# A change to a kernel

A Trainium2 kernel in raw Bass. Each change is traced through the code before it is run; then its result is given, and at the end why.

## The inputs

From the reference program:

~~~python
D_MODEL = 1024
BATCH = 1
SEQ = 128
DEPTH = 1
DEC_BATCH = 1
DEC_SEQ = 512
PAST_LEN = 128
GRID_W = 64
HEAD_DIM = 64
N_Q_HEADS = 8
N_KV_HEADS = 2
GQA_GROUP = N_Q_HEADS // N_KV_HEADS
D_ATTN = N_Q_HEADS * HEAD_DIM
D_KV = N_KV_HEADS * HEAD_DIM
RWKV_HEAD = 64
N_RWKV_HEADS = 8
D_RWKV = N_RWKV_HEADS * RWKV_HEAD
DECAY_LORA = 32
AAA_LORA = 32
GATE_LORA = 96
D_RWKV_IN = 3 * D_RWKV + 2 * DECAY_LORA + 2 * AAA_LORA + GATE_LORA
D_IN = D_ATTN + 2 * D_KV + D_RWKV_IN
D_MIX = D_ATTN + D_RWKV
RWKV_SPLITS = [D_RWKV, 2 * D_RWKV, 3 * D_RWKV, 3 * D_RWKV + 2 * DECAY_LORA, 3 * D_RWKV + 2 * DECAY_LORA + 2 * AAA_LORA]
N_GROUPS = 4
EXPERTS_PER_GROUP = 4
N_EXPERTS = N_GROUPS * EXPERTS_PER_GROUP
TOP_K_FINE = 2
D_EXPERT = 512
Q_BLOCK = 128
ROPE_THETA = 10000.0
NORM_EPS = 1e-6
GN_EPS = 64e-5
DECAY_SCALE = 0.6065306597
kernel_name = 'hymba_gqa_rwkv7_hmoe_diffusion_step'
~~~

The reference program's inputs, by name, type and shape:

~~~text
x_prompt: float32 [1, 128, 1024]
x_sample: float32 [1, 512, 1024]
cache_k: float32 [1, 1, 128, 2, 64]
cache_v: float32 [1, 1, 128, 2, 64]
state_rwkv: float32 [1, 1, 2, 8, 64, 64]
c: float32 [1, 1024]
c_ctx: float32 [1024]
w_mod: float32 [1, 1024, 6144]
b_mod: float32 [1, 6144]
norm1_g: float32 [1, 1024]
norm2_g: float32 [1, 1024]
w_in: float32 [1, 1024, 2528]
mu_shift: float32 [1, 2, 1760]
q_norm_g: float32 [1, 64]
k_norm_g: float32 [1, 64]
w0: float32 [1, 2, 512]
w_lora_up: float32 [1, 2, 32, 512]
a0: float32 [1, 2, 512]
a_lora_up: float32 [1, 2, 32, 512]
g_lora_up: float32 [1, 96, 512]
k_k: float32 [1, 512]
k_a: float32 [1, 512]
r_k: float32 [1, 8, 64]
ln_x_g: float32 [1, 512]
ln_x_b: float32 [1, 512]
w_out: float32 [1, 1024, 1024]
router_c: float32 [1, 1024, 4]
router_c_b: float32 [1, 4]
router_f: float32 [1, 1024, 16]
router_f_b: float32 [1, 16]
exp_gate: float32 [1, 16, 1024, 512]
exp_up: float32 [1, 16, 1024, 512]
exp_down: float32 [1, 16, 512, 1024]
~~~

## The kernel

This version passes the check below. Parts that the changes do not touch are left out, as marked.

~~~python
from contextlib import ExitStack
import numpy as np
import concourse.bass as bass
from concourse import mybir
F32 = mybir.dt.float32
I32 = mybir.dt.int32
ACT = mybir.ActivationFunctionType
ALU = mybir.AluOpType
AX = mybir.AxisListType
P = 128
D = 1024
KT = D // P
# ... lines 13 to 21 left out
D_RWKV = 512
# ... lines 23 to 29 left out
NG, EPG, NE = 4, 4, 16
FE = 512
QROWS = 32
CAPQ = (4, 3, 5, 2, 2, 4, 2, 2, 4, 3, 3, 3, 3, 4, 2, 2)
FIXED = (1, 0)
STORED = sum(CAPQ) // 4 - 1
# ... lines 36 to 64 left out
    half, pos = q // C, q % C
# ... lines 66 to 120 left out
def build(nc, x_prompt, x_sample, cache_k, cache_v, state_rwkv, c, c_ctx, w_mod, b_mod, norm1_g, norm2_g, w_in,
# ... lines 122 to 125 left out
    with ctx:
# ... lines 127 to 133 left out
        ps = ctx.enter_context(nc.psum_tensor("ps", [P, 8, 512], F32))
        def view(at, *shape):
            n = int(np.prod(shape))
            assert at + n <= 53000, (at, n)
            v = arena[:, at:at + n]
            if len(shape) == 1:
                return v
            names = "abcdef"[:len(shape)]
            return v.rearrange("p (%s) -> p %s" % (" ".join(names), " ".join(names)), **dict(zip(names, shape)))
# ... lines 143 to 166 left out
        LORA_AT = top[0]
# ... lines 168 to 186 left out
        CB = top[0]
# ... lines 188 to 193 left out
        xg_d = nc.dram_tensor("gathered_tokens", (SPARE_ROW + P, D), F32, kind="Internal").ap()
        yg_d = nc.dram_tensor("expert_outputs", (NR * P, D), F32, kind="Internal").ap()
        mod_d = nc.dram_tensor("mod_scratch", (2, 4 * D), F32, kind="Internal").ap()
        MIX_SUMS_END = R + 4 * T + T + PAST + 8 * NC4 * T + 2 * NTT * D_RWKV + 24 * P + T + 120
        at = R
        xs = view(at, NTT, D); at += NTT * D
        w_low = view(at, KT, LORA_IN + GATE_LORA)
        small_at = at + 3300; at += 4 * D
# ... lines 202 to 206 left out
        htmp = view(at, 2, D); at += 2 * D
# ... lines 208 to 243 left out
        def landed(what):
            return 16 * turn_in_slot[what]
# ... lines 246 to 270 left out
        ksq = view(R + NTT * D + 640, NC4, T)
# ... lines 272 to 276 left out
        qn = view(R + NTT * D, NTT, 640)
        sq = qn
        hss, hrs = view(R + NTT * D + 3200, NTT, 10), view(R + NTT * D + 3250, NTT, 10)
# ... lines 280 to 420 left out
        with nc.Block() as block:
            @block.sync
            def _(sp):
# ... lines 424 to 426 left out
                for n, (what, slot) in enumerate(order1):
                    src, w = chunk_of(what)
                    if held_by[what]:
# ... lines 430 to 432 left out
                        elif kind == "qkv":
                            sp.wait_ge(qkv_mm, 2 * NTT)
                        elif kind == "rw":
# ... lines 436 to 442 left out
                    for e in ZERO_BEHIND.get(n, ()):
# ... lines 444 to 482 left out
            def _(act):
# ... lines 484 to 486 left out
                act.dma_start(brows[0:2 * KT, :], b_mod[0, 0:2 * D].rearrange("(k p) -> k p", p=P)).then_inc(ld_bg, 16)
# ... lines 488 to 589 left out
            def _(dve):
                ch = Chain(dve, dve1)
                dve.memset(rstd, 1.0).then_inc(ones_set, 1)
                def scaled(tt):
                    one = slice(tt, tt + 1)
                    dve.wait_ge(act1, tt + 1)
                    dve.tensor_scalar(ssq[:, one], ssq[:, one], 1.0 / D, EPS, ALU.mult, ALU.add).then_inc(var_ok, 1)
# ... lines 597 to 752 left out
            def _(pe):
                def four_columns(bank, what, row=0, first=True, last=True):
                    pe.wait_ge(ld_ring[slot_of(what)], landed(what))
# ... lines 756 to 773 left out
                def q_project(tt, half):
# ... lines 775 to 778 left out
                    if tt == 0:
                        pe.wait_ge(ld_ring[slot_of(("qkv", half))], landed(("qkv", half)))
# ... lines 781 to 818 left out
                pe.wait_ge(ld_ring[slot_of(("rw", 3))], landed(("rw", 3)))
# ... lines 820 to 855 left out
                def beside_last(k):
# ... lines 857 to 860 left out
                    for tt in VALUES_BESIDE.get(k, ()):
# ... lines 862 to 884 left out
                for n, e in list(enumerate(E_ORDER))[N_LOW:]:
                    what = ("rw", e // 4)
                    if n in (2, 6, 10):
                        pe.wait_ge(ld_ring[slot_of(what)], landed(what))
# ... lines 889 to 903 left out
                    for J in MOD2_AT.get(n, ()):
                        mod2(J)
            @block.sync
            def _(sp):
# ... lines 908 to 911 left out
                sp.dma_start(yg_d[STORED * P:, :].rearrange("p (h n) -> p h n", n=512),
# ... lines 913 to 1154 left out
            def _(dve):
# ... lines 1156 to 1167 left out
                def product(n, k):
# ... lines 1169 to 1175 left out
                    elif k == 1:
                        dve.tensor_tensor(K__, K__, by_chunk(rws[:, 4 + c4, :]), ALU.mult).then_inc(bk_ok, 1)
                    elif k == 2:
# ... lines 1179 to 1188 left out
                    elif k == 3:
                        dve.tensor_tensor(B__, B__, ei, ALU.mult)
                    elif k == 4:
# ... lines 1192 to 1320 left out
        shift2, gate1, gain2 = (view(CHM + n * CHUNK, 2, D) for n in (8, NCH, NCH + 2))
# ... lines 1322 to 1338 left out
        with nc.Block() as block:
            @block.sync
            def _(sp):
                assert steps_until(1, 0, 2) <= 2 and steps_until(0, 0, 4) <= 4
                assert steps_until(1, 7, NCH) <= 6 and steps_until(1, 4, 7) <= 8
                for s in range(2, STEPS):
# ... lines 1345 to 1348 left out
                    for k, done in enumerate((d1_mm, l5_mm, d2_mm)):
# ... lines 1350 to 1356 left out
                        elif s in (4, 5):
# ... lines 1358 to 1393 left out
            def _(pe):
# ... lines 1395 to 1435 left out
                def right_sides(s):
                    S, u = state_in(s), UV[s % 2]
                    for z in range(2):
# ... lines 1439 to 1441 left out
                        elif s:
# ... lines 1443 to 1683 left out
                                dve.tensor_tensor(by_head(S1), by_head(S1), pc_, ALU.mult).then_inc(s_ok[z], 1)
                            else:
                                dve.tensor_tensor(by_head(S1), by_head(sn), pc_, ALU.mult).then_inc(s_ok[z], 1)
                    for z in range(2):
                        if visited(z, s):
                            q = token_half(z, s)
                            ya = rows(ytok, q)[:, chunk_at(z, s) // 2]
                            dve.wait_ge(y_mm, s + 1)
                            dve.wait_ge(y_ok[1 - z], last_step(1 - z, chunk_at(z, s)) + 1)
                            dve.tensor_tensor(ya, ya, rows(ps, q)[:, BY, :].rearrange("q (h n) -> q h n", n=C), ALU.add).then_inc(y_ok[z], 1)
        HALF = NC4 * T
        rwT, yn = view(CB, NC4, T), view(CB + HALF, NCH, NC4, C)
        catT = [attnX, rwT]
        WOUT = CHM
        h2 = [view(P + D, D), view(P, D), view(CB + HALF + 2 * D, D), view(CB + HALF + D, D), view(CB + HALF, D)]
        XS = 53000 - NTT * D
        xs2 = view(XS, NTT, D)
        gate2 = view(XS - 2 * D, 2, D)
        RING, PIECE = XS - 2 * D - 9 * KT * FE, KT * FE
        h2T = view(CB + HALF + 3 * D, 2, 4, P)
        def h2T_of(tt, k4):
            return h2T[:, tt % 2] if k4 else rwT[:, :, tt * P:(tt + 1) * P]
        assert YACC + NCH * NC4 * C <= XS - 2 * D and RING >= CB + HALF
        wg = [view(RING + j * PIECE, KT, FE) for j in (1, 8, 5)]
        wu = [view(RING + j * PIECE, KT, FE) for j in (2, 3, 6)]
# ... lines 1709 to 1714 stand in the diff
            w = exp_gate[0, e] if isinstance(e, int) else exp_gate[0][bass.ds(e, 1)].squeeze(0)
            return w.rearrange("(p k) n -> p k n", p=P)
        def up_of(e):
            w = exp_up[0, e] if isinstance(e, int) else exp_up[0][bass.ds(e, 1)].squeeze(0)
            return w.rearrange("(p k) n -> p k n", p=P)
        def down_of(e):
            w = exp_down[0, e] if isinstance(e, int) else exp_down[0][bass.ds(e, 1)].squeeze(0)
            return w.rearrange("(p k) n -> p k n", p=P)
        def landed(n):
            return 16 * (n // 3 + 1)
        def expert_at(eng, n):
            return eng.value_load(plan_i[0:1, n:n + 1], min_val=0, max_val=NE - 1)
        def row_at(eng, n):
            return eng.value_load(plan_i[0:1, NE + n:NE + n + 1], min_val=0, max_val=(NE - 1) * T)
        xg = [view(P, D), view(CB + D, D)]
        SEGS = [[(0, 0, 0, 2), (1, 2, 0, 2)], [(0, 0, 2, CAPQ[0] - 2), (1, CAPQ[0] - 2, 2, CAPQ[1] - 2)]] + [[] for _ in range(NR - 2)]
        for n in range(len(FIXED), NE):
            at, to = sum(CAPQ[:n]), sum(CAPQ[:n + 1])
            for r in range(at // 4, (to - 1) // 4 + 1):
                lo, hi = max(at, 4 * r), min(to, 4 * r + 4)
                SEGS[r].append((n, lo - 4 * r, lo - at, hi - lo))
        assert all(sum(nq for _, _, _, nq in one) == 4 for one in SEGS)
        FIRST_ROUND = [min(r for r in range(NR) if n in [i for i, _, _, _ in SEGS[r]]) for n in range(NE)]
        LAST_ROUND = [max(r for r in range(NR) if n in [i for i, _, _, _ in SEGS[r]]) for n in range(NE)]
        def load_rows(eng, r):
            for n, c0, q0, nq in SEGS[r]:
                if n < len(FIXED):
                    src = xg_d[FIXED[n] * T + QROWS * q0:FIXED[n] * T + QROWS * (q0 + nq), :]
                else:
                    src = xg_d[bass.ds(row_at(eng, n) + QROWS * q0, QROWS * nq), :]
                eng.dma_start(xg[r % 2][QROWS * c0:QROWS * (c0 + nq)], src).then_inc(ld_first, 16)
        def rows_landed(r):
            return 16 * sum(len(one) for one in SEGS[:r + 1]) if r < 2 else 16 * (r // 2)
        lv = [LORA_AT]
        def small_view(*shape):
            v = view(lv[0], *shape)
            lv[0] += int(np.prod(shape))
            assert lv[0] <= LORA_AT + 4 * D_RWKV
# ... lines 1753 to 1771 left out
        part_logits = view(P + 2 * D, 2, P)
        assert P + 2 * D + 2 * P <= _CONST["ones"][0]
# ... lines 1774 to 1784 left out
        scattered.append(sem("scattered_2"))
        parts_ok = act5
        ld_cols, rw_ok, base_mm, x2a_ok, h2c_ok = sem("ld_mod_columns"), sem("route_w_ok"), sem("base_mm"), sem("x2_half_ok"), sem("turned_half_ok")
        attn_read, row_ok = sem("attn_read"), sem("row_numbers_ok")
        BATCHES = ((0, 3), (3, 4), (4, NTT))
        RANK_PLACE = ((0, 64), (1, 128), (5, 0))
        def logit_bank(tt):
            return (0, 0, 1, 1, 5)[tt]
        def part_at(tt):
            return 2 * P + (tt % 2) * P
        yo, hid, xgT, sg, hidT = view(CB, D), view(CB + 2 * D, FE), view(P + D, KT, P), view(P + 2 * D, FE), view(LORA_AT + 4 * D_RWKV, 4, P)
        assert CB + 2 * D + FE <= RING and P + 2 * D + FE <= _CONST["prio"][0] and lv[0] <= LORA_AT + 4 * D_RWKV
        (xgT_mm, xgT_ok, g6_mm, u6_mm, sg_ok, hsg_ok, hid_ok, hT6_mm, hT6_ok, y6_mm, yo_ok) = (sem(n) for n in (
            "xgT_mm", "xgT_ok", "gate_mm", "up_mm", "sig6_ok", "gsig_ok", "hid_ok", "hidT_mm", "hidT_ok", "down_mm",
            "yo_ok"))
        over_ok = sem("over_ok")
        (o_rows, o_gate, o_up, o_down, o_xt, o_xo, o_gm, o_um, o_sg, o_hs, o_hid, o_ht, o_ho, o_ym, o_ya, o_yv) = (sem(n) for n in (
            "o_rows", "o_gate_w", "o_up_w", "o_down_w", "o_turned", "o_turn_ok", "o_gate_mm", "o_up_mm", "o_sig", "o_gsig", "o_hid",
            "o_hid_mm", "o_hidT", "o_down_mm", "o_y_act", "o_y_dve"))
        GA, UP, XT0, HT, Y0 = 0, 1, 2, 4, 5
        OSLOT = 2
        assert LAST_ROUND[NE - 3] == STORED - 1 and NE % 3 == 1 and STORED % 2 and FIRST_ROUND[NE - 2] == STORED
        iota = view(LORA_AT - P, P)
        early_ok, ld_iota, m7_ok, oh_mm, oh_ok, f_mm, y7, st7 = (sem(n) for n in (
            "early_rows_ok", "ld_iota", "weights_by_row", "weights_turned", "weights_by_slot", "final_mm", "y7", "st7"))
# ... lines 1810 to 1817 stand in the diff
        def y_rows(r):
            return xg[1] if r == STORED - 1 else y_last if r == STORED else yo
        def hid_turned(r):
            return hidT_next if r == STORED - 1 else hidT
        by_row = [sq.rearrange("p a b -> p (a b)")[:, 0:P], sq.rearrange("p a b -> p (a b)")[:, P:],
                  sq2.rearrange("p a b -> p (a b)")[:, 0:P], sq2.rearrange("p a b -> p (a b)")[:, P:]]
        one_choice = view(CB + 2 * D + FE, P)
        slot_a, slot_b = view(LORA_AT + 5 * D_RWKV, P), xg[0][:, 0:512].rearrange("p (c t) -> p c t", t=P)
        assert CB + 2 * D + FE + P <= RING and KT * (NG + NE) + NG + NE + 2 * NTT + 2 * NC4 * NCH >= 2 * P
        rel = small_view(2, 2, NTT)
        ORDER7 = [(tt, half) for half in range(2) for tt in (1, 2, 3, 0, 4)]
        BANKS7 = (0, 1, 2, 3, 4, 7)
        BATCH_IN, BATCHES7 = {9: 0, 10: 1}, ((0, 1, 2, 3), (4,))
        def by_slot(tt):
            return slot_b[:, tt] if tt < 4 else slot_a
        def down_bank(r):
            return XT0 if r == STORED - 1 else Y0
        o_by_slot, o_by_row = flat0[:, 0:NTT * P].rearrange("p (t s) -> p t s", s=P), flat0[:, D:D + NTT * P].rearrange("p (t s) -> p t s", s=P)
        o_scaled = flat0[:, 2 * D:3 * D]
        def halves7(v):
            return v.rearrange("p (h n) -> p h n", h=2)
        def tiles_of(r):
            if len(SEGS[r]) == 1:
                return [(0, P, SEGS[r][0][0])]
            w = 64 if all(nq == 2 for _, _, _, nq in SEGS[r]) else 32
# ... lines 1843 to 1845 left out
        with nc.Block() as block:
            @block.sync
            def _(sp):
# ... lines 1849 to 1852 left out
                for a, i in enumerate((2, 1)):
                    for cc in range(2):
                        sp.dma_start(mod_cols[:, a, cc, :], mod_d[cc, D * i:D * (i + 1)].rearrange("(k p) -> p k", p=P),
                                     allow_slow_non_contiguous=True).then_inc(ld_cols, 16)
                for i, dst, done in ((2, gain2, ld_m2), (1, shift2, ld_m2), (3, gate2, ld_g2b)):
                    for cc in range(2):
                        sp.dma_start(dst[:, cc, :], mod_d[cc, D * i:D * (i + 1)].partition_broadcast(P)).then_inc(done, 16)
                sp.dma_start(wu[0], exp_up[0, FIXED[0]].rearrange("(p k) n -> p k n", p=P)).then_inc(ld_u[0], 16)
                sp.wait_ge(cat_ok, NTT)
                for n in range(2):
                    sp.dma_start(wg[n], gate_of(FIXED[n])).then_inc(ld_g[n], 16)
                sp.wait_ge(scattered[0], 96)
                sp.wait_ge(scattered[1], 32)
                load_rows(sp, 0)
                sp.wait_ge(mix_mm, 2 * NTT)
                sp.dma_start(wu[1], up_of(FIXED[1])).then_inc(ld_u[1], 16)
                sp.wait_ge(attn_read, 1)
                sp.dma_start(wd[0], down_of(FIXED[0])).then_inc(ld_d[0], 16)
                sp.wait_ge(h2_ok, NTT)
                sp.wait_ge(table_ok, 1)
                sp.wait_ge(scattered[2], 32)
                load_rows(sp, 1)
                e = expert_at(sp, 2)
                sp.dma_start(wg[2], gate_of(e)).then_inc(ld_g[2], 16)
                sp.dma_start(wu[2], up_of(e)).then_inc(ld_u[2], 16)
                sp.dma_start(wd[1], down_of(FIXED[1])).then_inc(ld_d[1], 16)
                sp.dma_start(wd[2], down_of(e)).then_inc(ld_d[2], 16)
                sp.dma_start(iota, consts[:, NCONST + 8 * C:]).then_inc(ld_iota, 16)
                order = sorted((3 * FIRST_ROUND[n] + (0, 1, 5)[k], n, k) for n in range(3, NE) for k in range(3))
                for _, n, k in order:
                    r = LAST_ROUND[n - 3]
                    e = expert_at(sp, n)
                    if k == 0:
                        sp.wait_ge(g6_mm, r + 1)
                        sp.dma_start(wg[n % 3], gate_of(e)).then_inc(ld_g[n % 3], 16)
                    elif k == 1:
# ... lines 1889 to 1896 stand in the diff
                for n, (tt, half) in enumerate(ORDER7):
                    sp.wait_ge(y7, n + 1)
                    store(tt, half)
                sp.wait_ge(over_ok, 1)
                more = n_over(sp)
                with sp.If(more > 0):
                    sp.wait_ge(y6_mm, NR + 1)
                    sp.wait_ge(st7, 32 * NTT)
                    with sp.Fori(0, NOV) as j:
                        with sp.If(j < more):
                            e = sp.value_load(over_i[0:1, bass.ds(j + 1, 1)], min_val=0, max_val=NE - 1)
                            sp.wait_ge(o_gm, j + 1)
                            sp.dma_start(wg[OSLOT], gate_of(e)).then_inc(o_gate, 16)
                            sp.wait_ge(o_um, j + 1)
                            sp.dma_start(wu[OSLOT], up_of(e)).then_inc(o_up, 16)
                            sp.wait_ge(o_ym, j + 1)
                            sp.dma_start(wd[OSLOT], down_of(e)).then_inc(o_down, 16)
                    sp.wait_ge(o_end, 1)
                    for tt, half in ORDER7:
                        store(tt, half)
                    sp.wait_ge(st7, 64 * NTT)
                sp.wait_ge(st7, 32 * NTT)
            @block.gpsimd
            def _(pool):
                for b, (t0, t1) in enumerate(BATCHES):
                    pool.wait_ge(slot_ok, b + 1)
                    for tt in range(t0, t1):
                        for r in range(2):
                            pool.indirect_dma_start(
                                out=xg_d, out_offset=bass.IndirectOffsetOnAxis(ap=slot_i[:, r * NTT + tt:r * NTT + tt + 1], axis=0),
                                in_=h2[tt], in_offset=None).then_inc(scattered[b], 16)
                pool.wait_ge(scattered[2], 32)
                pool.wait_ge(row_ok, 1)
                pool.wait_ge(ld_u[2], landed(2))
                for r in range(2, NR):
                    pool.wait_ge(xgT_mm, r - 1)
                    pool.indirect_dma_start(
                        out=xg[r % 2], out_offset=None, in_=xg_d,
                        in_offset=bass.IndirectOffsetOnAxis(ap=row_i[:, r:r + 1], axis=0)).then_inc(ld_xg[r % 2], 16)
                pool.wait_ge(early_ok, 1)
                pool.wait_ge(y_st, 16 * STORED)
                for tt in (1, 2, 3, 0, 4):
                    for r, dst in enumerate((yA, yB)):
                        pool.indirect_dma_start(
                            out=dst[tt], out_offset=None, in_=yg_d,
                            in_offset=bass.IndirectOffsetOnAxis(ap=back_i[:, r * NTT + tt:r * NTT + tt + 1], axis=0)).then_inc(got[tt], 16)
            @block.scalar
            def _(act):
# ... lines 1945 to 1985 left out
                def sigmoid(r):
                    act.wait_ge(g6_mm, r + 1)
                    act.activation(sg, ps[:, GA, :], ACT.Sigmoid).then_inc(sg_ok, 1)
                def x_out(r):
                    act.wait_ge(xgT_mm, r + 1)
                    act.activation(xgT, ps[:, XT0:XT0 + 2, :].rearrange("p b (k t) -> p (b k) t", t=P), ACT.Copy).then_inc(xgT_ok, 1)
# ... lines 1992 to 1997 left out
                def h_out(r):
                    act.wait_ge(hT6_mm, r + 1)
                    act.activation(hid_turned(r), ps[:, HT, :].rearrange("p (k t) -> p k t", t=P), ACT.Copy).then_inc(hT6_ok, 1)
                def y_store(r):
                    act.wait_ge(yo_ok, r + 1)
                    act.dma_start(yg_d[r * P:(r + 1) * P, :], y_rows(r)).then_inc(y_st, 16)
                sum_squares(0)
                sum_squares(1)
                x2_turned(0)
                sum_squares(2)
                logits_out(0)
                x2_turned(1)
                logits_out(1)
                x2_turned(2)
                logits_out(2)
                half_squares(3, 0)
                x2_turned(3, (0,))
                half_squares(3, 1)
                x2_turned(3, (1,))
                root_square(3)
                logits_out(3)
                half_squares(4, 0)
                x2_turned(4, (0,))
                half_squares(4, 1)
                x_out(0)
                root_square(4)
                logits_out(4)
                sigmoid(0)
# ... lines 2026 to 2033 stand in the diff
                        x_out(r + 1)
                    if r < STORED - 1:
                        y_store(r - 1)
                    h_out(r)
                    if r == STORED - 1:
                        y_store(r - 1)
                    if r in BATCH_IN:
                        oh_out(BATCH_IN[r])
                    if r == STORED - 1:
                        y_store(r)
                act.wait_ge(over_ok, 1)
                more = n_over(act)
                with act.If(more > 0):
                    act.wait_ge(y7, 2 * NTT)
                    with act.Fori(0, NOV) as j:
                        with act.If(j < more):
                            row = act.value_load(over_i[0:1, bass.ds(j + 1 + NOV, 1)], min_val=0, max_val=SPARE_ROW)
                            act.dma_start(xg[0], xg_d[bass.ds(row, P), :]).then_inc(o_rows, 16)
                            act.wait_ge(o_xt, j + 1)
                            act.activation(xgT, ps[:, XT0:XT0 + 2, :].rearrange("p b (k t) -> p (b k) t", t=P), ACT.Copy).then_inc(o_xo, 1)
                            act.wait_ge(o_gm, j + 2)
                            act.activation(sg, ps[:, GA, :], ACT.Sigmoid).then_inc(o_sg, 1)
                            act.wait_ge(o_ht, j + 1)
                            act.activation(hidT, ps[:, HT, :].rearrange("p (k t) -> p k t", t=P), ACT.Copy).then_inc(o_ho, 1)
                            act.wait_ge(o_ym, j + 2)
                            act.activation(yo[:, 0:512], ps[:, Y0, :], ACT.Copy).then_inc(o_ya, 1)
# ... lines 2060 to 2064 left out
            def _(pe):
# ... lines 2066 to 2077 left out
                def mix_half(tt, half, k4, js=range(NC4)):
# ... lines 2079 to 2084 left out
                    elif tt == NTT - 1 and half and NC4 - 1 in js:
# ... lines 2086 to 2095 left out
                def x2_turn(tt, halves=(0, 1)):
                    if tt == 0:
                        pe.wait_ge(cat_ok, NTT)
                    elif 0 in halves:
# ... lines 2100 to 2178 left out
                mix_half(4, 0, 0, (0,))
                x2_turn(3, (1,))
                part_logits_of(3, (0,))
                mix_half(4, 0, 0, (1,))
                part_logits_of(3, (1,))
                mix_half(4, 0, 0, (2,))
                logits_of(3)
                mix_half(4, 0, 0, (3,))
                mix_half(4, 1, 0, (0, 1))
                ranks(1)
                mix_half(4, 1, 0, (2, 3))
                pe.wait_ge(cat_ok, NTT)
                mix_half(4, 0, 1)
                mix_half(4, 1, 1)
                x2_turn(4, (0,))
                part_logits_of(4, (0,))
                x2_turn(4, (1,))
                def x_turn(r):
                    pe.wait_ge(ld_xg[r % 2] if r > 1 else ld_first, rows_landed(r))
                    for k in range(KT):
                        mm = pe.transpose(ps[:, XT0 + k // 4, (k % 4) * P:(k % 4 + 1) * P], xg[r % 2][:, k::KT], ident)
                    mm.then_inc(xgT_mm, 1)
                def products(r, w, b, k0, k1):
                    for k in range(k0, k1):
                        for c, m, n in tiles_of(r):
                            mm = pe.matmul(ps[c:c + m, b, :], xgT[:, k, c:c + m], w[n % 3][:, k, :], start=(k == 0), stop=(k == KT - 1))
                    return mm
                def weights_landed(r, which):
                    landed_ = {"gate": ld_g, "up": ld_u, "down": ld_d}[which]
                    for n, _, q0, _ in SEGS[r]:
                        if q0 == 0:
                            pe.wait_ge(landed_[n % 3], landed(n))
                def gate_up(r):
                    pe.wait_ge(xgT_ok, r + 1)
                    for w, b, which, done in ((wg, GA, "gate", g6_mm), (wu, UP, "up", u6_mm)):
                        weights_landed(r, which)
                        products(r, w, b, 0, KT).then_inc(done, 1)
                def h_turn(r):
                    pe.wait_ge(hid_ok, r + 1)
                    for k in range(4):
                        mm = pe.transpose(ps[:, HT, k * P:(k + 1) * P], hid[:, k::4], ident)
                    mm.then_inc(hT6_mm, 1)
                def oh_turn(b):
                    pe.wait_ge(m7_ok, b + 1)
                    if b:
                        pe.wait_ge(oh_ok, b)
                    for a, n in enumerate(BATCHES7[b]):
                        mm = pe.transpose(ps[:, 7, a * P:(a + 1) * P], by_row[a], ident)
                    mm.then_inc(oh_mm, 1)
                def late_rows(n, tt, half):
                    pe.matmul(ps[:, BANKS7[n % 6], :], by_slot(tt), y_last[:, 512 * half:512 * half + 512], start=True, stop=True).then_inc(f_mm, 1)
                def down(r):
                    weights_landed(r, "down")
                    pe.wait_ge(hT6_ok, r + 1)
                    if r == STORED - 1:
                        pe.wait_ge(xgT_ok, NR)
                    elif r:
                        pe.wait_ge(yo_ok, min(r, STORED - 1))
# ... lines 2237 to 2243 stand in the diff
                x_turn(0)
                part_logits_of(4, (1,))
                pe.wait_ge(slot_ok, 2)
                pe.wait_ge(xgT_ok, 1)
                weights_landed(0, "gate")
                products(0, wg, GA, 0, 1)
                logits_of(4)
                products(0, wg, GA, 1, 4)
                ranks(2)
# ... lines 2253 to 2270 stand in the diff
                        oh_turn(BATCH_IN[r])
                down(STORED - 1)
                gate_up(STORED)
                h_turn(STORED)
                down(STORED)
                pe.wait_ge(oh_ok, 2)
                pe.wait_ge(yo_ok, STORED)
                for n, (tt, half) in enumerate(ORDER7):
                    if tt == 1:
                        pe.wait_ge(yo_ok, STORED + 1 + half)
                    if n >= 6:
                        pe.wait_ge(y7, n - 5)
                    late_rows(n, tt, half)
                pe.wait_ge(over_ok, 1)
                more = n_over(pe)
                with pe.If(more > 0):
                    for one in (o_gm, o_um, o_ym, o_acc):
                        pe.nop().then_inc(one, 1)
                    pe.wait_ge(y7, 2 * NTT)
                    with pe.Fori(0, NOV) as j:
                        with pe.If(j < more):
                            pe.wait_ge(o_acc, j * NTT + 1)
                            pe.wait_ge(o_rows, j * 16 + 16)
                            for k in range(KT):
                                mm = pe.transpose(ps[:, XT0 + k // 4, (k % 4) * P:(k % 4 + 1) * P], xg[0][:, k::KT], ident)
                            mm.then_inc(o_xt, 1)
                            pe.wait_ge(o_xo, j + 1)
                            pe.wait_ge(o_gate, j * 16 + 16)
                            for k in range(KT):
                                mm = pe.matmul(ps[:, GA, :], xgT[:, k, :], wg[OSLOT][:, k, :], start=(k == 0), stop=(k == KT - 1))
                            mm.then_inc(o_gm, 1)
                            pe.wait_ge(o_up, j * 16 + 16)
                            for k in range(KT):
                                mm = pe.matmul(ps[:, UP, :], xgT[:, k, :], wu[OSLOT][:, k, :], start=(k == 0), stop=(k == KT - 1))
                            mm.then_inc(o_um, 1)
                            pe.wait_ge(o_hid, j + 1)
                            for k in range(4):
                                mm = pe.transpose(ps[:, HT, k * P:(k + 1) * P], hid[:, k::4], ident)
                            mm.then_inc(o_ht, 1)
                            pe.wait_ge(o_ho, j + 1)
                            pe.wait_ge(o_down, j * 16 + 16)
                            for half in range(2):
                                for k in range(4):
                                    mm = pe.matmul(ps[:, Y0 + half, :], hidT[:, k, :], wd[OSLOT][:, k, half * 512:(half + 1) * 512],
                                                   start=(k == 0), stop=(k == 3))
                            mm.then_inc(o_ym, 1)
                            pe.wait_ge(o_m, j + 1)
                            for tt in range(NTT):
                                mm = pe.transpose(ps[:, XT0 + tt // 4, (tt % 4) * P:(tt % 4 + 1) * P], o_by_row[:, tt], ident)
                            mm.then_inc(o_mt, 1)
                            pe.wait_ge(o_oh, j + 1)
                            pe.wait_ge(o_ya, j + 1)
                            pe.wait_ge(o_yv, j + 1)
                            for tt in range(NTT):
                                if tt >= 2:
                                    pe.wait_ge(o_acc, j * NTT + tt)
                                for half in range(2):
                                    mm = pe.matmul(ps[:, (GA, Y0)[tt % 2] + half, :], o_by_slot[:, tt], yo[:, 512 * half:512 * half + 512],
                                                   start=True, stop=True)
                                mm.then_inc(o_fm, 1)
            @block.vector
            def _(dve):
                ch = Chain(dve, dve5)
                def bc(v, n):
                    return v.unsqueeze(2).to_broadcast([P, v.shape[1], n])
                def tile_of(v, tt):
                    return v[:, 2 * tt:2 * tt + 2].rearrange("p a b c -> p (a b) c")
                def centre(tt):
                    ya, gm = tile_of(yacc, tt), gmean[:, 8 * tt:8 * tt + 8]
                    ch(dve.tensor_reduce(gm, ya, AX.X, ALU.add))
                    ch(dve.tensor_scalar(gm, gm, 1.0 / C, None, ALU.mult))
                    dve.tensor_tensor(ya, ya, bc(gm, C), ALU.subtract).then_inc(gm_ok, 1)
                def spread(tt):
# ... lines 2344 to 2379 left out
                def stretches(r):
                    for n, c0, q0, nq in SEGS[r]:
                        c = c0
                        while c < c0 + nq:
                            wide_ = min(c0 + nq - c, (4, 1, 2, 1)[c])
                            yield n, QROWS * (q0 - c0), slice(QROWS * c, QROWS * (c + wide_))
# ... lines 2386 to 2414 left out
                def scale_of(tt):
# ... lines 2416 to 2420 left out
                    dve.tensor_scalar(ssq[:, tt:tt + 1], ssq[:, tt:tt + 1], 1.0 / D, EPS, ALU.mult, ALU.add).then_inc(v2_ok, 1)
# ... lines 2422 to 2598 left out
                def result_rows():
# ... lines 2600 to 2612 left out
                    ch(dve.tensor_tensor(limit_f, limit_f, back_f, ALU.mult))
                    lookup(back_f, outE)
                    ch(dve.tensor_tensor(back_f, back_f, limit_f, ALU.add))
                    ch(dve.tensor_tensor(back_f, back_f, slot_f, ALU.add))
                    ch(dve.scalar_tensor_tensor(back_f, far_f, 64.0, back_f, ALU.mult, ALU.add))
                    ch(dve.tensor_scalar(limit_f, back_f, float(NR * P - 1), None, ALU.min))
                    dve.tensor_copy(back_i[:, :], limit_f.rearrange("p r t -> p (r t)")).then_inc(early_ok, 1)
                    for i in range(2):
                        ch(dve.tensor_scalar(rel[:, i], back_f, -float((STORED + i) * P), None, ALU.add))
                def weigh(t0, t1):
                    ts = slice(t0, t1)
                    dve.wait_ge(e2_ok, 1)
                    ch(dve.tensor_reduce(gsum[:, ts], expc[:, ts], AX.X, ALU.add))
                    ch(dve.tensor_scalar(m1f[:, ts], e2[:, ts], 1.0, None, ALU.add))
                    ch(dve.tensor_tensor(m1f[:, ts], m1f[:, ts], gsum[:, ts], ALU.mult))
                    ch(dve.reciprocal(wsel[:, 0, ts], m1f[:, ts]))
                    ch(dve.tensor_tensor(wsel[:, 1, ts], wsel[:, 0, ts], e2[:, ts], ALU.mult))
                def weight_of(step, to, i, tt):
                    step(dve.scalar_tensor_tensor(to, iota, rel[:, i, 0, tt:tt + 1], wsel[:, 0, tt:tt + 1].to_broadcast([P, P]), ALU.is_equal, ALU.mult))
                    step(dve.scalar_tensor_tensor(one_choice, iota, rel[:, i, 1, tt:tt + 1], wsel[:, 1, tt:tt + 1].to_broadcast([P, P]), ALU.is_equal, ALU.mult))
                    return dve.tensor_tensor(to, to, one_choice, ALU.add)
                def weights_by_row(b):
                    dve.wait_ge(ld_iota, 16)
                    if b:
                        dve.wait_ge(oh_mm, b)
# ... lines 2638 to 2646 stand in the diff
                    cols = slice(512 * half, 512 * half + 512)
                    dve.wait_ge(f_mm, n + 1)
                    dve.tensor_tensor(yA[tt][:, cols], yA[tt][:, cols], ps[:, BANKS7[n % 6], :], ALU.add).then_inc(y7, 1)
                def gated_hidden(r):
                    dve.wait_ge(sg_ok, r + 1)
                    dve.tensor_tensor(sg, sg, ps[:, GA, :], ALU.mult).then_inc(hsg_ok, 1)
                def hidden(r):
                    gated_hidden(r)
                    up_hidden(r)
                def up_hidden(r):
                    dve.wait_ge(hsg_ok, r + 1)
                    dve.wait_ge(u6_mm, r + 1)
                    dve.tensor_tensor(hid, sg, ps[:, UP, :], ALU.mult).then_inc(hid_ok, 1)
                def slot_gates(r):
                    if r == STORED:
                        dve.wait_ge(g6_mm, NR)
                    elif r == STORED - 1:
                        dve.wait_ge(xgT_mm, NR)
                    elif r:
                        dve.wait_ge(y_st, 16 * r)
                    ch(dve.tensor_scalar(y_rows(r), gate2[:, 0], of_prompt[:, 0, r:r + 1], None, ALU.mult))
                    ch(dve.scalar_tensor_tensor(y_rows(r), gate2[:, 1], of_prompt[:, 1, r:r + 1], y_rows(r), ALU.mult, ALU.add))
                def y_half(r, half):
                    cols = slice(512 * half, 512 * half + 512)
                    return dve.tensor_tensor(y_rows(r)[:, cols], y_rows(r)[:, cols], ps[:, down_bank(r) + half, :], ALU.mult)
                def y_out(r):
                    dve.wait_ge(y6_mm, r + 1)
                    y_half(r, 0)
                    y_half(r, 1).then_inc(yo_ok, 1)
                hidden(0)
                prompt_slots()
# ... lines 2678 to 2685 stand in the diff
                        result_rows()
# ... lines 2687 to 2701 stand in the diff
                early_sum(3)
                dve.wait_ge(y6_mm, NR + 1)
                y_half(STORED, 1).then_inc(yo_ok, 1)
                early_sum(0)
                final(0)
                final(1)
                early_sum(4)
                for n in range(2, 2 * NTT):
                    final(n)
                dve.wait_ge(over_ok, 1)
                more = n_over(dve)
                with dve.If(more > 0):
                    with dve.Fori(0, NOV) as j:
                        with dve.If(j < more):
                            dve.wait_ge(o_sg, j + 1)
                            dve.tensor_tensor(sg, sg, ps[:, GA, :], ALU.mult).then_inc(o_hs, 1)
                            dve.wait_ge(o_hs, j + 1)
                            dve.wait_ge(o_um, j + 2)
                            dve.tensor_tensor(hid, sg, ps[:, UP, :], ALU.mult).then_inc(o_hid, 1)
                            dve.wait_ge(o_ym, j + 2)
                            dve.tensor_copy(yo[:, 512:], ps[:, Y0 + 1, :]).then_inc(o_yv, 1)
                            done = [0]
                            def step(ins):
                                done[0] += 1
                                ins.then_inc(o_dv, 1)
# ... lines 2727 to 2731 left out
                            for tt in range(NTT):
# ... lines 2733 to 2735 left out
                                step(dve.tensor_tensor(halves7(o_scaled), halves7(gate2[:, cc]), ps[:, (GA, Y0)[tt % 2]:(GA, Y0)[tt % 2] + 2, :], ALU.mult))
# ... lines 2737 to 2742 left out
_OUTS = [((1, T_CTX, D), 'float32'), ((1, T_LAT, D), 'float32'), ((1, 1, T_CTX, NKV, HD), 'float32'),
# ... lines 2744 to 2761 left out
~~~

## The check

Each version is built for the chip and then run in the instruction-level simulator with its race detector on. The run must end, and the outputs must be finite and agree with the reference within bounds. A version can fail by a data race, a semaphore race, a deadlock, NaN or inf, wrong values, a read of memory that it has not written, or a refusal by the build. The simulator fills memory that was never written with NaN and refuses most reads of bytes that still belong to an earlier tile. The race detector takes semaphore waits and drains, with what follows from them, as order. Queue order serves between TensorE's matmuls and transposes, except in the row-tile case below; on another engine it does not order a compute instruction's write after an earlier compute instruction's read, whatever the distance. It also counts as data races, when nothing orders them, two engines on one PSUM bank and 32-partition quadrant, reads included; two matmuls from different row tiles of one tiling mode into one bank and quadrant; and two Pool instructions in which different Q7 cores both read or both write the same 16 partitions, the cores being counted from each operand's start partition. A wait on an engine's compute instruction covers its earlier compute instructions. Most reads of SBUF or PSUM bytes last written under another tensor's name are refused, padding included.

## Change 1, to the kernel above

~~~diff
--- before.py
+++ after.py
@@ -1709,6 +1709,9 @@
         wd = [view(RING + j * PIECE, 4, D) for j in (7, 4, 0)]
         assert CB + HALF + 4 * D <= RING + PIECE and CB + 2 * HALF <= RING + PIECE and RING + 3 * PIECE <= CHM
         assert CHM + 2 * KT * 512 <= RING + 6 * PIECE and CHM + (NCH + 4) * CHUNK + HALF <= RING + 8 * PIECE
+        wd_late = [view(RING + 8 * PIECE, 4, D), view(RING + 3 * PIECE, 4, D)]
+        def wd_of(n):
+            return wd[n % 3] if n < NE - 2 else wd_late[n - NE + 2]
         ld_g, ld_u, ld_d = ([sem(f"{n}_{u}") for u in range(3)] for n in ("ld_gate_w", "ld_up_w", "ld_down_w"))
         ld_xg, ld_first, y_st = [sem("ld_xg_0"), sem("ld_xg_1")], sem("ld_first_rows"), sem("y_stored")
         def gate_of(e):
@@ -1810,8 +1813,7 @@
         got = [sem(f"gathered_{tt}") for tt in range(NTT)]
         o_m, o_mt, o_oh, o_fm, o_acc, o_dv, o_end = (sem(n) for n in (
             "o_by_row", "o_turned_w", "o_by_slot", "o_final_mm", "o_added", "o_dve", "o_end"))
-        row_parts = [wg[1].rearrange("p k n -> p (k n)")[:, D * i:D * (i + 1)] for i in range(4)]
-        row_parts += [wu[1].rearrange("p k n -> p (k n)")[:, D * i:D * (i + 1)] for i in range(4)]
+        row_parts = [wd[2][:, i] for i in range(4)] + [wd[0][:, i] for i in range(4)]
         yA, yB = row_parts[0:NTT], row_parts[NTT:] + [xg[1], yo]
         flat0 = wg[0].rearrange("p k n -> p (k n)")
         y_last, hidT_next = flat0[:, 0:D], xg[0][:, 512:].rearrange("p (k t) -> p k t", t=P)
@@ -1889,8 +1891,11 @@
                         sp.wait_ge(u6_mm, r + 1)
                         sp.dma_start(wu[n % 3], up_of(e)).then_inc(ld_u[n % 3], 16)
                     else:
-                        sp.wait_ge(y6_mm, r + 1)
-                        sp.dma_start(wd[n % 3], down_of(e)).then_inc(ld_d[n % 3], 16)
+                        if n < NE - 2:
+                            sp.wait_ge(y6_mm, r + 1)
+                        else:
+                            sp.wait_ge(g6_mm if n == NE - 2 else u6_mm, STORED)
+                        sp.dma_start(wd_of(n), down_of(e)).then_inc(ld_d[n % 3], 16)
                 def store(tt, half):
                     dst, cols = y_prompt[0] if tt == 0 else y_sample[0, (tt - 1) * P:tt * P, :], slice(512 * half, 512 * half + 512)
                     sp.dma_start(dst[:, cols], yA[tt][:, cols]).then_inc(st7, 16)
@@ -2026,8 +2031,8 @@
                 act.wait_ge(d2_ok, 1)
                 act.activation(expc, expc, ACT.Exp)
                 act.activation(e2, e2, ACT.Exp).then_inc(e2_ok, 1)
+                x_out(1)
                 h_out(0)
-                x_out(1)
                 for r in range(1, NR):
                     sigmoid(r)
                     if r + 1 < NR:
@@ -2237,7 +2242,7 @@
                     for half in range(2):
                         for k in range(4):
                             for c, m, n in tiles_of(r):
-                                mm = pe.matmul(ps[c:c + m, down_bank(r) + half, :], hid_turned(r)[:, k, c:c + m], wd[n % 3][:, k, half * 512:(half + 1) * 512],
+                                mm = pe.matmul(ps[c:c + m, down_bank(r) + half, :], hid_turned(r)[:, k, c:c + m], wd_of(n)[:, k, half * 512:(half + 1) * 512],
                                                start=(k == 0), stop=(k == 3))
                         if half or r == STORED:
                             mm.then_inc(y6_mm, 1)
@@ -2253,18 +2258,16 @@
                 products(0, wg, GA, 4, KT).then_inc(g6_mm, 1)
                 weights_landed(0, "up")
                 products(0, wu, UP, 0, KT).then_inc(u6_mm, 1)
+                x_turn(1)
                 h_turn(0)
                 pe.wait_ge(slot_ok, 3)
-                down(0)
-                x_turn(1)
                 for r in range(1, STORED):
                     gate_up(r)
                     x_turn(r + 1)
                     if r == STORED - 1:
                         pe.wait_ge(hT6_ok, r)
                         h_turn(r)
-                    if r > 1:
-                        down(r - 1)
+                    down(r - 1)
                     if r < STORED - 1:
                         h_turn(r)
                     if r in BATCH_IN:
@@ -2638,9 +2641,13 @@
                     for a, n in enumerate(BATCHES7[b]):
                         ch(weight_of(ch, by_row[a], 0, n))
                     dve.tensor_copy(one_choice[:, 0:1], by_row[0][:, 0:1]).then_inc(m7_ok, 1)
-                def early_sum(tt):
+                def both_choices(tt):
                     dve.wait_ge(got[tt], 32)
                     ch(dve.scalar_tensor_tensor(yA[tt], yB[tt], e2[:, tt:tt + 1], yA[tt], ALU.mult, ALU.add))
+                def early_sum(tt):
+                    both_choices(tt)
+                    with_token(tt)
+                def with_token(tt):
                     ch(dve.scalar_tensor_tensor(yA[tt], yA[tt], wsel[:, 0, tt:tt + 1], xs2[:, tt, :], ALU.mult, ALU.add))
                 def final(n):
                     tt, half = ORDER7[n]
@@ -2678,8 +2685,6 @@
                 hot = overflow_table()
                 overflow_rows(hot)
                 dve.wait_ge(ld_g2b, 32)
-                slot_gates(0)
-                y_out(0)
                 for r in range(1, STORED):
                     hidden(r)
                     if r == 2:
@@ -2687,15 +2692,15 @@
                         weigh(0, NTT)
                     if r in BATCH_IN:
                         weights_by_row(BATCH_IN[r])
-                    if r > 1:
-                        slot_gates(r - 1)
-                        y_out(r - 1)
+                    slot_gates(r - 1)
+                    y_out(r - 1)
                 slot_gates(STORED - 1)
                 y_out(STORED - 1)
                 gated_hidden(STORED)
                 slot_gates(STORED)
+                both_choices(1)
                 up_hidden(STORED)
-                early_sum(1)
+                with_token(1)
                 early_sum(2)
                 dve.wait_ge(y6_mm, NR)
                 y_half(STORED, 0).then_inc(yo_ok, 1)
~~~

### Trace

1. The hunks, in order.
- Hunk 1: adds `wd_late` = ring pieces 8 and 3, and `wd_of(n)` for n = 14, 15. Piece 8 is `wg[1]`, piece 3 is `wu[1]`.
- Hunk 2: `row_parts` (yA, yB) move from `wg[1]`, `wu[1]` to `wd[2]` (piece 0) and `wd[0]` (piece 7).
- Hunk 3: SP loads down weights 14 and 15 into `wd_late`, behind `g6_mm >= STORED` and `u6_mm >= STORED`; `ld_d[n % 3]` is unchanged.
- Hunk 4: ACT runs `x_out(1)` before `h_out(0)`; touches `xgT`, banks 2, 3, 4.
- Hunk 5: `down` reads `wd_of(n)`.
- Hunk 6: PE runs `x_turn(1)` before `h_turn(0)`; `down(0)` moves into trip r = 1.
- Hunk 7: `early_sum` is split in two.
- Hunks 8, 9: `slot_gates(0)`, `y_out(0)` move into trip r = 1; `both_choices(1)` moves before `up_hidden(STORED)`.

2. Constants. `sum(CAPQ)` = 48, `STORED` = 11, NR = 12 (`xgT_mm >= NR` after `x_turn(11)`). Cumulative starts: expert 9 at 28, 10 at 31, 11 at 34, 12 at 37, 13 at 40, 14 at 44, 15 at 46. Last rounds: expert 10 → 8, 11 → 9, 12 → 9, 13 → 10; experts 14 and 15 lie in round 11 only. This agrees with `LAST_ROUND[NE - 3] == STORED - 1` and `FIRST_ROUND[NE - 2] == STORED`. `g6_mm` and `u6_mm` reach r + 1 after round r. `y6_mm` reaches r + 1 after `down(r)` for r ≤ 10, then 12 and 13.

3. `wd_late`: can the load overwrite live weights? The last expert in slot 1 is 13, read in round 10. The load of expert 14's down weights into piece 8 waits `g6_mm >= 11`, which covers the last read of `wg[1]`. Expert 15's into piece 3 waits `u6_mm >= 11`, which covers `wu[1]`. Both shapes are 4·1024 = 8·512 floats, one piece, all views of `arena`. The first read, `down(11)`, follows `weights_landed(11, "down")`: `ld_d[2] >= 80`, `ld_d[0] >= 96`.

4. Can those two values be met by different increments? `ld_d[2]` reaches 64 with expert 11 and `ld_d[0]` reaches 80 with expert 12; both are awaited in `down(8)` and `down(9)`. SP's order key is 3·FIRST_ROUND + (0, 1, 5): expert 13's down load has key 35, experts 14 and 15's have key 38. The former waits `y6_mm >= 9`. On PE, `down(9)` comes after `gate_up(10)`, so SP's wait `g6_mm >= 11` covers `down(8)` but not `down(9)`. Expert 11 has FIRST_ROUND 8, so `ld_d[2] >= 64` is passed in `down(8)`: closed. Expert 12 has FIRST_ROUND 9, so `pe.wait_ge(ld_d[0], 80)` stands in `down(9)`, in trip r = 10, after `gate_up(10)` and `x_turn(11)`.

5. Follow `ld_d[0]`. SP issues expert 12's down load (key 32) after `y6_mm >= LAST_ROUND[9] + 1` = 8. Then key 33: gate loads of 14 and 15 wait `g6_mm >= 10`; key 34: up loads wait `u6_mm >= 10`; key 35 waits `y6_mm >= 9`; key 38: expert 14 waits `g6_mm >= 11`, expert 15 waits `u6_mm >= 11` and then increments `ld_d[0]` by 16. Before the change that load waited `y6_mm >= LAST_ROUND[12] + 1` = 10, the end of `down(9)`, which follows the wait for 80. That wait is removed. `u6_mm` = 11 is raised in `gate_up(10)`, and every `g6_mm`, `u6_mm` and `y6_mm` wait on SP before key 38 is met by PE instructions ahead of `down(9)`. PE before that point has waited on `ld_d[0]` only up to 64 (expert 9, in `down(7)`). It has waited on `ld_u[1] >= 80` for expert 13, whose load (key 31) is issued before expert 12's down load, so nothing is learned from it. The Trainium skill, "DMA: Bandwidth & Descriptors", states that completion is not in issue order and that two DMAs in flight on one semaphore let the later one's increments fill the earlier one's count. So the increments of expert 15's load are unordered against expert 12's load and against the wait `ld_d[0] >= 80`: that wait can be met by a mix of both. This is a semaphore race, present in the ordering on every schedule.

6. Start of the pipeline, `x_out(1)` early. It writes `xgT` after `act.wait_ge(xgT_mm, 2)`. `x_turn(1)` follows the round-0 up products on PE, and a wait on an engine's compute instruction covers its earlier compute instructions, so the reads of `xgT` are done. `x_turn(1)` writes banks 2, 3, last read by `x_out(0)`; `pe.wait_ge(xgT_ok, 1)` precedes it. Whether `logits_of(4)` or `part_logits_of` leave readers in banks 2, 3 is in lines left out; `logit_bank` and `RANK_PLACE` name only banks 0, 1, 5.

7. Deadlock at the start? `x_turn(1)` needs `load_rows(sp, 1)`, behind `h2_ok`, `table_ok`, `scattered[2]`. DVE runs `hidden(0)` then `prompt_slots()` and `overflow_table()`; `hidden(0)` needs only `sg_ok` 1 and `u6_mm` 1, both ahead of `x_turn(1)`. The lines that raise `table_ok` are left out; the printed DVE lines there need neither `h_turn(0)` nor `x_turn(1)`, so no printed cycle forms.

8. Banks GA and UP in `gate_up(1)`. Before, `x_out(1)` followed `h_out(0)`. Now `gate_up(1)` follows `h_turn(0)`, which carries `pe.wait_ge(hid_ok, 1)`; that covers DVE's reads of both banks, and through `sg_ok` ACT's read. `sigmoid(1)` writes `sg` after `g6_mm >= 2`, downstream of the same `hid_ok`. `hidden(1)` writes `hid` after `u6_mm >= 2`, which covers `h_turn(0)`.

9. `down(0)` in trip 1 waits `hT6_ok >= 1` and writes banks 5, 6 after `pe.wait_ge(slot_ok, 3)`. `h_turn(1)` follows it; `h_out(1)` overwrites `hidT` after `hT6_mm >= 2`, covering `down(0)`. SP: expert 3's down load (key 11) waits `y6_mm >= 2`; `down(1)` is in trip 2, needing gate, up and down loads of experts 0 to 2 only. Round 3 uses expert 4 (start 14), keys 9, 10, ahead of 11. No cycle. ACT `y_store(0)` comes after `sigmoid(1)` and `x_out(2)`, matching DVE's new order `hidden(1)`, `y_out(0)`.

10. Gathers into `wd[2]`, `wd[0]`. Last readers are experts 11 and 12 in `down(9)`. Pool waits `y_st >= 176`, which includes `y_store(10)` ← `yo_ok` 11 ← `y6_mm` 11, covering `down(9)`. The overflow path reloads `wd[2]` under the stored yA; it waits `st7 >= 32 * NTT` first, but its later `store` reads yA from the same piece, a possible wrong value only when `more > 0`.

11. `both_choices(1)` waits `got[1] >= 32`. The gathers need `early_ok` and `y_st` 176; ACT issues `y_store(10)` in trip 10, needing `yo_ok` 11, raised earlier on DVE. The wait does not depend on `up_hidden(11)`. The body of `Chain` is left out.

12. Weighing. The early steps close on printed lines, apart from omitted parts. The overflow overlap depends on the data. The missing order on `ld_d[0]` between expert 15's increment and the wait for 80 in `down(9)` holds on every schedule and comes earlier. The detector could instead name the resulting read of `wd[0]` as a data race, but the semaphore is the first fault; the forecast is a semaphore race.

Verdict before the run: it fails with a semaphore race (chance of passing: 14 in 100).

### Result

The version failed with a semaphore race.

~~~text
SemaphoreRace: PE (I-8255) waits for semaphore $157 ld_down_w_0 >= 80, which can be met by SP (I-6644) (incremented it to 80) and also by SP (I-6749) (incremented it to 96): on hardware the wait may pass after either.
~~~

## Trying a fix

Step 5 found it: PE's `ld_d[0] >= 80` is `down(9)`'s wait for expert 12, and SP's increment to 96 is expert 15's. A repair must order the 96 after the counted 80; SP waits for that before issuing. Step 10's overflow overlap is mended through `wd[1]`.

~~~diff
--- before.py
+++ after.py
@@ -1896,4 +1896,5 @@
                         else:
                             sp.wait_ge(g6_mm if n == NE - 2 else u6_mm, STORED)
+                            sp.wait_ge(ld_d[n % 3], landed(n - 3))
                         sp.dma_start(wd_of(n), down_of(e)).then_inc(ld_d[n % 3], 16)
                 def store(tt, half):
@@ -1916,5 +1917,5 @@
                             sp.dma_start(wu[OSLOT], up_of(e)).then_inc(o_up, 16)
                             sp.wait_ge(o_ym, j + 1)
-                            sp.dma_start(wd[OSLOT], down_of(e)).then_inc(o_down, 16)
+                            sp.dma_start(wd[1], down_of(e)).then_inc(o_down, 16)
                     sp.wait_ge(o_end, 1)
                     for tt, half in ORDER7:
@@ -2315,5 +2316,5 @@
                             for half in range(2):
                                 for k in range(4):
-                                    mm = pe.matmul(ps[:, Y0 + half, :], hidT[:, k, :], wd[OSLOT][:, k, half * 512:(half + 1) * 512],
+                                    mm = pe.matmul(ps[:, Y0 + half, :], hidT[:, k, :], wd[1][:, k, half * 512:(half + 1) * 512],
                                                    start=(k == 0), stop=(k == 3))
                             mm.then_inc(o_ym, 1)
~~~

`landed(12)` is 80 and `landed(11)` is 64, so both late loads start only after the counted increments. SP issued those earlier loads itself, so no cycle forms. Slot 1 of the down weights is last read for expert 13 in `down(10)`, before the overflow path, and holds no result rows. The remaining risk is a hidden fault at the moved start of the pipeline or in left-out lines. Chance of passing: 84 in 100.

The patched version passed the check.

The run confirms that no `ld_d[0]` race or other fault shows in the check; the version was not run on a chip. The patch cures it: expert 15's load starts after expert 12's has landed, giving up that overlap. The try's "must" is too strict: ordering the increment to 96 after PE's wait for 80, or giving expert 15's load a semaphore of its own, would also remove this race. For expert 14 the new wait is redundant, since `g6_mm >= 11` already follows `down(8)`. Moving the overflow weights to `wd[1]` takes them off yA on the printed lines; no run tested that hunk alone.

## Why change 1 failed

The rule comes from the Trainium skill, "DMA: Bandwidth & Descriptors": two DMAs in flight on one semaphore let the later one's increments fill the earlier one's count. In the passing kernel, `sp.wait_ge(y6_mm, r + 1)` with r = 9 held expert 15's load until the end of `down(9)`, past the wait. A chip could otherwise read a partly loaded `wd[0]` if expert 12's load landed late (not run).

The trace in hindsight. Step 5 decided it. Step 9 has a false number: expert 3 starts at 12, so its first round is 3 and its down load has key 14, not 11; keys 9 and 10 still come ahead of it, and the step's conclusion holds. Steps 6, 7 and 11 rested on left-out lines (`logits_of`, `table_ok`, `Chain`); the patched version leaves those places alone and passes, so no fault showed there in the check. The first result settles step 12's doubt: the semaphore is reported, not the read of `wd[0]`. The second fault of step 10, the overflow reload of `wd[2]` under yA, is removed in the patched version by the use of `wd[1]`; whether it would have failed the check was not run.

To carry over. When a DMA load moves to another buffer and gets an earlier wait, check the semaphore it still increments as well as the memory it writes: every earlier wait on that semaphore that does not count the new increment, or the increments which that wait counts, should be ordered before the new increment, or the load given another semaphore for which this holds.
